# Reordered attention start, first score maximum, q-transpose copies, input-norm transposes and layer-end hand-off in a two-layer encoder kernel

A Trainium2 kernel in raw Bass, reviewed for correctness before it was run.

## The reference

~~~python
import math
import jax, jax.numpy as jnp
from jax import lax
import numpy as np
D_MODEL = 1024
BATCH = 1
SEQ = 256
DEPTH = 2
N_HEADS = 16
N_KV_HEADS = 4
HEAD_DIM = D_MODEL // N_HEADS
KV_GROUP = N_HEADS // N_KV_HEADS
QKV_DIM = (N_HEADS + 2 * N_KV_HEADS) * HEAD_DIM
SCALE = HEAD_DIM ** -0.5
GRID_W = 64
ROPE_THETA = 10000.0
ROPE_AXIS_DIM = HEAD_DIM // 2
Q_BLOCK = 128
WINDOW = 128
N_MIXERS = 2
N_REL_BUCKETS = 32
REL_MAX_DIST = 128
N_GROUPS = 4
EXPERTS_PER_GROUP = 4
N_EXPERTS = N_GROUPS * EXPERTS_PER_GROUP
TOP_K_IN_GROUP = 2
D_EXPERT = D_MODEL // 2
NORM_EPS = 1e-6
NEG_INF = -1e30
kernel_name = 'hybrid_axial_window_gqa_hier_moe_encoder'
def rmsnorm(x, g):
    xf = x.astype(jnp.float32)
    y = xf * lax.rsqrt(jnp.mean(xf * xf, axis=-1, keepdims=True) + NORM_EPS)
    return (y * g.astype(jnp.float32)).astype(x.dtype)
def rope_tables(pos):
    half = ROPE_AXIS_DIM // 2
    freqs = ROPE_THETA ** (-(jnp.arange(half, dtype=jnp.float32) * 2.0 / ROPE_AXIS_DIM))
    ang = pos.astype(jnp.float32)[:, None] * freqs[None, :]
    return jnp.cos(ang), jnp.sin(ang)
def apply_rope_1d(x, cos, sin):
    half = x.shape[-1] // 2
    xf = x.astype(jnp.float32)
    x1, x2 = xf[..., :half], xf[..., half:]
    c = cos[None, :, None, :]
    s = sin[None, :, None, :]
    return jnp.concatenate([x1 * c - x2 * s, x2 * c + x1 * s], axis=-1).astype(x.dtype)
def apply_axial_rope(x, row_cs, col_cs):
    xr = apply_rope_1d(x[..., :ROPE_AXIS_DIM], *row_cs)
    xc = apply_rope_1d(x[..., ROPE_AXIS_DIM:], *col_cs)
    return jnp.concatenate([xr, xc], axis=-1)
def t5_bucket(rel):
    nb = N_REL_BUCKETS // 2
    max_exact = nb // 2
    ret = jnp.where(rel > 0, nb, 0)
    n = jnp.abs(rel)
    large = max_exact + (jnp.log(jnp.maximum(n, 1).astype(jnp.float32) / max_exact)
                         / math.log(REL_MAX_DIST / max_exact) * (nb - max_exact)).astype(jnp.int32)
    large = jnp.minimum(large, nb - 1)
    return ret + jnp.where(n < max_exact, n, large)
def global_attention(q, k, v):
    B, S = q.shape[0], q.shape[1]
    nb = S // Q_BLOCK
    qb = q.reshape(B, nb, Q_BLOCK, N_KV_HEADS, KV_GROUP, HEAD_DIM).transpose(1, 0, 2, 3, 4, 5)
    def block(qblk):
        s = jnp.einsum('bqhgd,bkhd->bhgqk', qblk, k, preferred_element_type=jnp.float32) * SCALE
        p = jax.nn.softmax(s, axis=-1)
        return jnp.einsum('bhgqk,bkhd->bqhgd', p.astype(v.dtype), v)
    o = lax.map(block, qb)
    return o.transpose(1, 0, 2, 3, 4, 5).reshape(B, S, N_HEADS * HEAD_DIM)
def _band(t, nb):
    tb = t.reshape(nb, Q_BLOCK, N_KV_HEADS, HEAD_DIM)
    tp = jnp.pad(tb, ((1, 1), (0, 0), (0, 0), (0, 0)))
    return jnp.concatenate([tp[:-2], tp[1:-1], tp[2:]], axis=1)
def window_attention(q, k, v, rel_bias, sink):
    B, S = q.shape[0], q.shape[1]
    nb = S // Q_BLOCK
    rel = jnp.arange(3 * Q_BLOCK)[None, :] - Q_BLOCK - jnp.arange(Q_BLOCK)[:, None]
    bias = rel_bias.astype(jnp.float32)[:, t5_bucket(rel)]
    bias = bias.reshape(N_KV_HEADS, KV_GROUP, Q_BLOCK, 3 * Q_BLOCK)
    key_pos = jnp.arange(nb)[:, None] * Q_BLOCK + jnp.arange(3 * Q_BLOCK)[None, :] - Q_BLOCK
    valid = (jnp.abs(rel) <= WINDOW)[None] & ((key_pos >= 0) & (key_pos < S))[:, None, :]
    sink_f = sink.astype(jnp.float32).reshape(1, N_KV_HEADS, KV_GROUP, 1, 1)
    def one_seq(args):
        qs, ks, vs = args
        qb = qs.reshape(nb, Q_BLOCK, N_KV_HEADS, KV_GROUP, HEAD_DIM)
        kb, vb = _band(ks, nb), _band(vs, nb)
        s = jnp.einsum('nqhgd,nkhd->nhgqk', qb, kb, preferred_element_type=jnp.float32) * SCALE
        s = jnp.where(valid[:, None, None], s + bias[None], NEG_INF)
        sink_col = jnp.broadcast_to(sink_f, s.shape[:-1] + (1,))
        p = jax.nn.softmax(jnp.concatenate([s, sink_col], axis=-1), axis=-1)[..., :-1]
        o = jnp.einsum('nhgqk,nkhd->nqhgd', p.astype(vs.dtype), vb)
        return o.reshape(S, N_HEADS * HEAD_DIM)
    return lax.map(one_seq, (q, k, v))
def hier_moe(x, w_group, w_expert, w1, w3, w2):
    B, S, D = x.shape
    t = x.reshape(B * S, D)
    g_prob = jax.nn.softmax(jnp.einsum('td,dg->tg', t, w_group, preferred_element_type=jnp.float32), axis=-1)
    g_top, g_idx = lax.top_k(g_prob, 1)
    e_logits = jnp.einsum('td,de->te', t, w_expert, preferred_element_type=jnp.float32)
    e_logits = e_logits.reshape(-1, N_GROUPS, EXPERTS_PER_GROUP)
    e_in = jnp.einsum('tge,tg->te', e_logits, jax.nn.one_hot(g_idx[:, 0], N_GROUPS, dtype=jnp.float32))
    e_top, e_idx = lax.top_k(e_in, TOP_K_IN_GROUP)
    e_w = jax.nn.softmax(e_top, axis=-1) * g_top
    expert_id = g_idx * EXPERTS_PER_GROUP + e_idx
    combine = jnp.einsum('tk,tke->te', e_w, jax.nn.one_hot(expert_id, N_EXPERTS, dtype=jnp.float32)).astype(t.dtype)
    y = jnp.zeros_like(t)
    for e in range(N_EXPERTS):
        h = jax.nn.silu(t @ w1[e]) * (t @ w3[e])
        y = y + combine[:, e:e + 1] * (h @ w2[e])
    return y.reshape(B, S, D)
def setup_inputs(seed: int = 0) -> dict:
    key = jax.random.key(seed)
    ks = jax.random.split(key, 16)
    f32 = jnp.float32
    nrm = lambda k, shape, scale: jax.random.normal(k, shape, f32) * scale
    return {
        'x': nrm(ks[0], (BATCH, SEQ, D_MODEL), 1.0),
        'ln_mix': 1.0 + nrm(ks[1], (DEPTH, D_MODEL), 0.02),
        'w_qkv': nrm(ks[2], (DEPTH, D_MODEL, QKV_DIM), D_MODEL ** -0.5),
        'q_norm': 1.0 + nrm(ks[3], (DEPTH, HEAD_DIM), 0.02),
        'k_norm': 1.0 + nrm(ks[4], (DEPTH, HEAD_DIM), 0.02),
        'w_o': nrm(ks[5], (DEPTH, N_HEADS * HEAD_DIM, D_MODEL), (N_HEADS * HEAD_DIM) ** -0.5),
        'rel_bias': nrm(ks[6], (N_HEADS, N_REL_BUCKETS), 0.5),
        'sinks': nrm(ks[7], (DEPTH // N_MIXERS, N_HEADS), 0.5),
        'ln_ffn': 1.0 + nrm(ks[8], (DEPTH, D_MODEL), 0.02),
        'w_group': nrm(ks[9], (DEPTH, D_MODEL, N_GROUPS), D_MODEL ** -0.5),
        'w_expert': nrm(ks[10], (DEPTH, D_MODEL, N_EXPERTS), D_MODEL ** -0.5),
        'w1': nrm(ks[11], (DEPTH, N_EXPERTS, D_MODEL, D_EXPERT), D_MODEL ** -0.5),
        'w3': nrm(ks[12], (DEPTH, N_EXPERTS, D_MODEL, D_EXPERT), D_MODEL ** -0.5),
        'w2': nrm(ks[13], (DEPTH, N_EXPERTS, D_EXPERT, D_MODEL), D_EXPERT ** -0.5),
    }
def reference(x, ln_mix, w_qkv, q_norm, k_norm, w_o, rel_bias, sinks, ln_ffn, w_group, w_expert, w1, w3, w2):
    B, S, _ = x.shape
    rows_n = S // GRID_W
    rows = jnp.repeat(jnp.arange(rows_n), GRID_W)
    cols = jnp.tile(jnp.arange(GRID_W), rows_n)
    row_cs = rope_tables(rows)
    col_cs = rope_tables(cols)
    nq = N_HEADS * HEAD_DIM
    nk = N_KV_HEADS * HEAD_DIM
    for i in range(DEPTH):
        h = rmsnorm(x, ln_mix[i])
        qkv = h @ w_qkv[i]
        q = rmsnorm(qkv[..., :nq].reshape(B, S, N_HEADS, HEAD_DIM), q_norm[i])
        k = rmsnorm(qkv[..., nq:nq + nk].reshape(B, S, N_KV_HEADS, HEAD_DIM), k_norm[i])
        v = qkv[..., nq + nk:].reshape(B, S, N_KV_HEADS, HEAD_DIM)
        if i % N_MIXERS == 0:
            q = apply_axial_rope(q, row_cs, col_cs)
            k = apply_axial_rope(k, row_cs, col_cs)
            o = global_attention(q, k, v)
        else:
            o = window_attention(q, k, v, rel_bias, sinks[i // N_MIXERS])
        x = x + o @ w_o[i]
        x = x + hier_moe(rmsnorm(x, ln_ffn[i]), w_group[i], w_expert[i], w1[i], w3[i], w2[i])
    return x
_drawn_inputs = setup_inputs
def setup_inputs(seed=0):
    import zlib
    import numpy as np
    out = dict(_drawn_inputs(seed))
    spreads = {}
    factors = {'ln_mix': 8.0, 'q_norm': 3.485, 'k_norm': 8.0, 'sinks': 8.0}
    for name, (base, spread) in spreads.items():
        noise = np.random.default_rng([zlib.crc32(name.encode()), seed]).standard_normal(out[name].shape)
        drawn = base * np.exp(spread * noise) if base else spread * noise
        out[name] = __import__('jax').numpy.asarray(drawn.astype(out[name].dtype))
    for name, factor in factors.items():
        out[name] = (out[name] * factor).astype(out[name].dtype)
    return out
~~~

## The kernel before

This version passed the check below.

Parts that the change does not touch are left out, as marked.

~~~python
from contextlib import ExitStack
import concourse.bass as bass
import numpy as np
from concourse import mybir
F32 = mybir.dt.float32
I32 = mybir.dt.int32
ALU = mybir.AluOpType
ACT = mybir.ActivationFunctionType
AX = mybir.AxisListType.X
P = 128
D = 1024
SEQ = 256
TT = SEQ // P
KB = D // P
DEPTH = 2
HEADS, KV_HEADS, HD = 16, 4, 64
NQ, NKV = HEADS * HD, KV_HEADS * HD
QKV = NQ + 2 * NKV
SCALE = HD ** -0.5
EPS = 1e-6
NEG = -1e30
WINDOW = 128
BUCKETS = 32
GROUPS, PER_GROUP = 4, 4
EXPERTS = GROUPS * PER_GROUP
DE = 512
FB = DE // P
PAIRS = EXPERTS // 2
SLOTS = 64
ROUNDS = SEQ // SLOTS
UNIT = 4096
LOGITS = GROUPS + EXPERTS
REL = 2 * SEQ
STEPS = 2 * TT
SLICES = 2 * STEPS
DUOS = 2 * SLICES
# ... lines 37 to 60 left out
def encoder(nc, x, ln_mix, w_qkv, q_norm, k_norm, w_o, rel_bias, sinks, ln_ffn, w_group, w_expert,
            w1, w3, w2, table, spread, out):
    with ExitStack() as ctx:
        def sb(name, shape, dt=F32):
            return ctx.enter_context(nc.sbuf_tensor(name, shape, dt))
        def sem(name):
            return ctx.enter_context(nc.semaphore(name))
        x_sb = sb("x_sb", [P, TT, D])
        ring = sb("ring", [P, 6, UNIT])
        attw = sb("attw", [P, 5, UNIT])
        work = sb("work", [P, UNIT])
        TABLE = table.shape[1]
        consts = sb("consts", [P, TABLE])
        ones = sb("ones", [P, P])
        ropet = sb("ropet", [P, 2, 2, TT, HD])
        wr = sb("wr", [P, KB, LOGITS])
        gqk = sb("gqk", [P, DEPTH, 2, HD])
        gains = sb("gains", [P, 2 * DEPTH, KB])
        sink = sb("sink", [P, HEADS])
        stat = sb("stat", [P, 70])
        posm = sb("posm", [P, TT, EXPERTS])
        comb = sb("comb", [P, TT, EXPERTS])
        flag = sb("flag", [P, DEPTH], I32)
        ps = ctx.enter_context(nc.psum_tensor("ps", [P, 8, 512], F32))
        bias_dram = nc.dram_tensor("bias_rows", (HEADS, REL), F32, kind="Internal").ap()
        o = 0
        ident, o = consts[:, o:o + P], o + P
        flip, o = consts[:, o:o + P], o + P
        before, o = consts[:, o:o + P], o + P
        slot_no, o = consts[:, o:o + SLOTS], o + SLOTS
        group_no, o = consts[:, o:o + EXPERTS], o + EXPERTS
        rope_raw = consts[:, o:TABLE].rearrange("p (w t a s) -> p w t a s", w=2, t=TT, a=2)
        def ring_w13(which, e):
            return ring[:, 2 * which + e, :].rearrange("p (k f) -> p k f", k=KB)
        def ring_w2(e):
            return ring[:, 4 + e, :].rearrange("p (k f) -> p k f", k=FB)
        wqkv = [attw[:, u, :].rearrange("p (k f) -> p k f", k=KB) for u in range(3)]
# ... lines 98 to 106 left out
        pT = [attw[:, 0, o:o + 1024].rearrange("p (c t q) -> p c t q", c=2, t=TT) for o in (2048, 1024)]
        qT = attw[:, 1, 0:2048].rearrange("p (a t j q) -> p a t j q", a=2, t=TT, j=4)
        prob = attw[:, 1, 2048:4096].rearrange("p (b h k) -> p b h k", b=4, h=2)
        xT = work[:, 0:2048].rearrange("p (k t) -> p k t", k=KB)
# ... lines 111 to 128 left out
        top_at = work[:, 3840:3840 + 8 * 2 * TT].bitcast(mybir.dt.uint32)
        ssq, ms, root, rstd = stat[:, 0:2], stat[:, 2:4], stat[:, 4:6], stat[:, 6:8]
        ms_r2 = stat[:, 8:10]
        hs, hm, hr, hrq = (stat[:, 10 + 8 * n:18 + 8 * n] for n in range(4))
        mx, nb, sm, sd, se, rc, rs = (stat[:, 42 + 4 * n:46 + 4 * n].rearrange("p (b h) -> p b h", b=2) for n in range(7))
        x_landed = [sem(f"x_landed{tt}") for tt in range(TT)]
        table_landed, small_landed = sem("table_landed"), sem("small_landed")
# ... lines 136 to 138 left out
        wo_landed = sem("wo_landed")
        even_landed = [sem(f"even_landed{u}") for u in range(5)]
        odd_landed = [sem(f"odd_landed{u}") for u in range(5)]
        last_landed = sem("last_landed")
        bias_written, out_written = sem("bias_written"), sem("out_written")
        bias_landed = [sem(f"bias_landed{b}") for b in range(4)]
        consts_set, gains_turned, gains_ready = sem("consts_set"), sem("gains_turned"), sem("gains_ready")
        bias_made, bias_copied, rope_ready = sem("bias_made"), sem("bias_copied"), sem("rope_ready")
        squared, ms_ready, root_ready, rstd_ready = sem("squared"), sem("ms_ready"), sem("root_ready"), sem("rstd_ready")
        xt_done, xt_copied = sem("xt_done"), sem("xt_copied")
        qkv_done, sq_done, hms_ready, hroot_ready = sem("qkv_done"), sem("sq_done"), sem("hms_ready"), sem("hroot_ready")
        qkn_ready, turned, turn_copied = sem("qkn_ready"), sem("turned"), sem("turn_copied")
        scored, max_ready, exp_done, p_ready = sem("scored"), sem("max_ready"), sem("exp_done"), sem("p_ready")
        pt_done, pt_copied, pv_done, o_copied = sem("pt_done"), sem("pt_copied"), sem("pv_done"), sem("o_copied")
        wo_done, attn_added = sem("wo_done"), sem("attn_added")
        logits_done, exp_in, exp_out, sel_ready = sem("logits_done"), sem("exp_in"), sem("exp_out"), sem("sel_ready")
        pos_done, routed, flag_ready = sem("pos_done"), sem("routed"), sem("flag_ready")
        moe_out_dve, moe_out_act = sem("moe_out_dve"), sem("moe_out_act")
        dve_step, act_step = sem("dve_step"), sem("act_step")
        class MoeSems:
            def __init__(self, tag, credit):
                self.pg_built = sem(tag + "pg_built")
                self.pc_built = sem(tag + "pc_built")
                self.gathered = sem(tag + "gathered")
                self.xg_copied = sem(tag + "xg_copied")
                self.pc_turned = sem(tag + "pc_turned")
                self.pct_copied = sem(tag + "pct_copied")
                self.w1_used = sem(tag + "w1_used")
                self.w3_used = sem(tag + "w3_used")
                self.silu_done = sem(tag + "silu_done")
                self.h_ready = sem(tag + "h_ready")
                self.ht_done = sem(tag + "ht_done")
                self.ht_copied = sem(tag + "ht_copied")
                self.w2_used = sem(tag + "w2_used")
                self.y0_copied = sem(tag + "y0_copied")
                self.y1_copied = sem(tag + "y1_copied")
                self.scattered = sem(tag + "scattered")
                self.credit = credit
        main = MoeSems("m_", 0)
        extra = [MoeSems(f"x{L}_", 1) for L in range(DEPTH)]
        extra_landed = [sem(f"extra_landed{L}") for L in range(DEPTH)]
        SMALL = 16 * 5
# ... lines 181 to 188 left out
        def _(sp):
# ... lines 190 to 212 left out
            def load_over(L, i, load_pair, mine, others, done, others_done):
                n = PAIRS * L + i + 1
                sp.wait_ge(main.w1_used, n)
                load_pair(L, i + 2, (0,))
                sp.wait_ge(others[4], others_done)
                load_pair(L, i + 2, (1,))
                sp.wait_ge(main.w3_used, n)
                load_pair(L, i + 2, (2,))
                sp.wait_ge(mine[1], done)
                load_pair(L, i + 2, (3,))
                sp.wait_ge(main.w2_used, 2 * n)
                load_pair(L, i + 2, (4,))
            xv = x.rearrange("b (t p) d -> p (b t) d", p=P)
# ... lines 226 to 238 left out
            for L in range(DEPTH):
# ... lines 240 to 250 left out
                if L + 1 < DEPTH:
                    sp.wait_ge(main.w1_used, n)
                    load_wqkv(L + 1, 0)
                    load_wqkv(L + 1, 1)
                    sp.wait_ge(main.w3_used, n)
                    load_wqkv(L + 1, 2)
                    load_wo(L + 1, 0)
                    sp.wait_ge(main.w2_used, 2 * n)
                    load_wo(L + 1, 1)
                with sp.If(more_rounds(sp, L)):
                    with sp.Fori(0, ROUNDS - 1) as r:
                        with sp.Fori(0, PAIRS) as i:
                            sp.wait_ge(extra[L].w2_used, r * (2 * PAIRS) + 2 * i + 1)
                            for u in range(6):
                                load_unit(L, i, u, extra_landed[L])
                    sp.wait_ge(extra[L].scattered, (ROUNDS - 1) * PAIRS)
                if L + 1 < DEPTH:
                    load_even(L + 1, 0, range(5))
# ... lines 269 to 278 left out
        def _(pool):
# ... lines 280 to 282 left out
            for L in range(DEPTH):
                for w, g in enumerate((q_norm, k_norm)):
                    pool.dma_start(gqk[:, L, w, :], g[L:L + 1, :].broadcast_to([P, HD])).then_inc(small_landed, 16)
            pool.dma_start(sink[:, :], sinks.broadcast_to([P, HEADS])).then_inc(small_landed, 16)
# ... lines 287 to 291 left out
            pool.wait_ge(qkn_ready, 6 * (DEPTH - 1))
            for u in range(DUOS):
                s, b = divmod(u, 4)
                tt, a = divmod(s, 2)
                c, jj = b % 2, b // 2
                h = 8 * a + 4 * c + 2 * jj
                if u >= 4:
                    pool.wait_ge(max_ready, DUOS + u - 3)
                start = h * REL + P - P * tt
                tile = bass.AP(tensor=bias_dram.tensor, offset=start, ap=[[1, P], [REL, 2], [1, SEQ]])
                pool.dma_start(bias_sb[b], tile).then_inc(bias_landed[b], 16)
        @block.scalar
        def _(act):
# ... lines 305 to 323 left out
            for L in range(DEPTH):
                square_x(2 * L)
                if L == 0:
                    act.wait_ge(bias_made, 1)
                    act.copy(bias_rows, ps[0:HEADS, 3, 0:REL]).then_inc(bias_copied, 1)
                for g in range(6):
                    nh = KV_HEADS if g < 2 else 8
                    act.wait_ge(qkv_done, 6 * L + g + 1)
                    if g == 0:
                        act.wait_ge(rstd_ready, 2 * L + 1)
                    if L == 0 and g == 0:
                        act.wait_ge(bias_written, 16)
                    if 6 * L + g:
                        act.wait_ge(hms_ready, 6 * L + g)
                    act.activation(sq[:, 0:nh * HD], ps[:, g, 0:nh * HD], ACT.Square).then_inc(sq_done, 1)
                    act.wait_ge(hms_ready, 6 * L + g + 1)
                    act.activation(hr[:, 0:nh], hm[:, 0:nh], ACT.Sqrt).then_inc(hroot_ready, 1)
                    if g == 3:
                        act.wait_ge(turned, 5 * L + 1)
                        act.copy(kT.rearrange("p a t -> p (a t)"), ps[:, 6, :]).then_inc(turn_copied, 1)
                    if g == 4:
                        act.wait_ge(turned, 5 * L + 2)
                        act.copy(qT[:, 0, 0].rearrange("p j q -> p (j q)"), ps[:, 7, :]).then_inc(turn_copied, 1)
                for n, (a, tt) in enumerate(((0, 1), (1, 0), (1, 1))):
                    act.wait_ge(turned, 5 * L + 3 + n)
                    act.copy(qT[:, a, tt].rearrange("p j q -> p (j q)"), ps[:, 6 + n % 2, :]).then_inc(turn_copied, 1)
                def copy_probs(u):
                    v, c = divmod(u, 2)
                    act.wait_ge(pt_done, DUOS * L + u + 1)
                    if v >= 2:
                        act.wait_ge(pv_done, SLICES * L + v - 1)
                    act.copy(pT[v % 2][:, c],
                             ps[:, 4 + u % 2, :].rearrange("p (t q) -> p t q", t=TT)).then_inc(pt_copied, 1)
                for u in range(DUOS):
                    act.wait_ge(max_ready, DUOS * L + u + 1)
                    if u >= 4:
                        act.wait_ge(pt_done, DUOS * L + u - 3)
                    for h in range(2):
                        src, scale = (ps[:, u % 4, 256 * h:256 * h + 256], SCALE) if L == 0 else (prob[:, u % 4, h, :], 1.0)
                        last = act.activation(prob[:, u % 4, h, :], src, ACT.Exp, bias=nb[:, u % 2, h:h + 1],
                                              scale=scale, accum_out=sm[:, u % 2, h:h + 1])
                    if L == 1:
                        last = act.activation(se[:, u % 2, :], sd[:, u % 2, :], ACT.Exp)
                    last.then_inc(exp_done, 1)
                    if u >= 2:
                        copy_probs(u - 2)
                copy_probs(DUOS - 2)
                copy_probs(DUOS - 1)
                square_x(2 * L + 1)
                for n in range(2):
                    act.wait_ge(exp_in, 2 * L + n + 1)
                    if n == 0:
                        act.activation(rt[8][:, 0:TT * GROUPS], rt[8][:, 0:TT * GROUPS], ACT.Exp).then_inc(exp_out, 1)
                    else:
                        act.activation(rt[9][:, 0:TT], rt[9][:, 0:TT], ACT.Exp).then_inc(exp_out, 1)
                def moe_pair(m, R, i, load_last=False):
                    n = PAIRS * R + i
                    act.wait_ge(m.w1_used, n + 1)
                    act.activation(h_sb, ps[:, 6, :], ACT.Silu).then_inc(m.silu_done, 1)
                    act.wait_ge(m.ht_done, n + 1)
                    act.copy(hT.rearrange("p k s -> p (k s)"), ps[:, 6, :]).then_inc(m.ht_copied, 1)
                    act.wait_ge(m.pc_turned, n + 1)
                    act.copy(pcT.rearrange("p t c -> p (t c)"), ps[:, 5, 0:TT * P]).then_inc(m.pct_copied, 1)
                    act.wait_ge(m.w2_used, 2 * n + 2 + m.credit)
                    if load_last:
                        act.dma_start(ring_w2(1), w2v[L, 2 * i + 3]).then_inc(last_landed, 16)
                    act.copy(y_sb[:, 512:1024], ps[:, 5, :]).then_inc(m.y1_copied, 1)
                with act.Fori(0, PAIRS - 1) as i:
                    moe_pair(main, L, i, load_last=True)
                moe_pair(main, L, PAIRS - 1)
                with act.If(more_rounds(act, L)):
                    with act.Fori(0, ROUNDS - 1) as r:
                        with act.Fori(0, PAIRS) as i:
                            moe_pair(extra[L], r, i)
                    act.wait_ge(extra[L].scattered, (ROUNDS - 1) * PAIRS)
                act.wait_ge(main.scattered, PAIRS * (L + 1))
                for half in range(2):
                    act.copy(x_sb[:, 1, 512 * half:512 * half + 512], ps[:, 2 + half, :]).then_inc(moe_out_act, 1)
        @block.vector
        def _(dve):
            steps = [0]
            def step(ins):
                steps[0] += 1
                ins.then_inc(dve_step, 1)
                dve.wait_ge(dve_step, steps[0])
            dve.memset(ones[:, :], 1.0)
            dve.memset(rel_t[BUCKETS:BUCKETS + 1, :], NEG).then_inc(consts_set, 1)
            dve.wait_ge(gains_turned, 1)
            dve.tensor_copy(gains.rearrange("p n k -> p (n k)"), ps[:, 0, 0:2 * DEPTH * KB]).then_inc(gains_ready, 1)
# ... lines 413 to 431 left out
            def inverse_rms(n):
                dve.wait_ge(root_ready, n + 1)
                dve.reciprocal(rstd, root).then_inc(rstd_ready, 1)
                dve.wait_ge(rstd_ready, n + 1)
            def copy_xt(n, only=None):
                for tt in range(TT) if only is None else [only]:
                    for kh in range(2):
                        dve.wait_ge(xt_done, 4 * n + 2 * tt + kh + 1)
                        g = gains[:, n // 2 + DEPTH * (n % 2), 4 * kh:4 * kh + 4].unsqueeze(2).broadcast_to([P, 4, P])
                        dve.tensor_tensor(xT[:, 4 * kh:4 * kh + 4, P * tt:P * tt + P],
                                          ps[:, 4 + 2 * tt + kh, :].rearrange("p (k q) -> p k q", k=4), g,
                                          ALU.mult).then_inc(xt_copied, 1)
            def head_norm(L, g):
                tt, part = g % 2, g // 2
                nh = KV_HEADS if part == 0 else 8
                w = nh * HD
                dve.wait_ge(sq_done, 6 * L + g + 1)
                step(dve.tensor_reduce(hs[:, 0:nh], sq[:, 0:w].rearrange("p (h d) -> p h d", h=nh), AX, ALU.add))
                dve.tensor_scalar(hm[:, 0:nh], hs[:, 0:nh], ms_r2[:, tt:tt + 1], EPS, ALU.mult, ALU.add).then_inc(hms_ready, 1)
                dve.wait_ge(hroot_ready, 6 * L + g + 1)
                step(dve.reciprocal(hrq[:, 0:nh], hr[:, 0:nh]))
                step(dve.tensor_scalar(hs[:, 0:nh], hrq[:, 0:nh], rstd[:, tt:tt + 1], None, ALU.mult))
                heads = lambda ap: ap[:, 0:w].rearrange("p (h d) -> p h d", h=nh)
                step(dve.tensor_tensor(heads(t0), heads(ps[:, g, :]), hs[:, 0:nh].unsqueeze(2).broadcast_to([P, nh, HD]), ALU.mult))
                if part == 0:
                    dve.wait_ge(qkv_done, 6 * L + 2)
                    dve.tensor_scalar(vv[:, tt, :], ps[:, g, 256:512], rstd[:, tt:tt + 1], None, ALU.mult)
                    dst = kn[:, tt, :].rearrange("p (h d) -> p h d", h=nh)
                    shaped = lambda ap: ap[:, 0:w].rearrange("p (h d) -> p h d", h=nh)
                else:
                    slot = 2 * (part - 1) + tt
                    if slot >= 2:
                        dve.wait_ge(turned, 5 * L + slot)
                    dst = qn[:, slot % 2, :].rearrange("p (j c d) -> p c j d", j=4, c=2)
                    shaped = lambda ap: ap[:, 0:w].rearrange("p (c j d) -> p c j d", j=4, c=2)
                which = 0 if part else 1
                if L == 0:
                    C, S = ropet[:, which, 0, tt, :], ropet[:, which, 1, tt, :]
                    step(dve.tensor_tensor(heads(t1), heads(t0), C.unsqueeze(1).broadcast_to([P, nh, HD]), ALU.mult))
                    split = lambda ap: ap[:, 0:w].rearrange("p (h a f s) -> p h a f s", h=nh, a=2, f=2)
                    Sf = S.rearrange("p (a f s) -> p a f s", a=2, f=2)
                    for f in range(2):
# ... lines 474 to 478 left out
                else:
# ... lines 480 to 485 left out
                    ins.then_inc(qkn_ready, 1)
            def duo_max(L, u):
                bank = ps[:, u % 4, :].rearrange("p (h k) -> p h k", h=2)
                dve.wait_ge(scored, DUOS * L + u + 1)
                if L == 0:
                    step(dve.tensor_reduce(mx[:, u % 2, :], bank, AX, ALU.max))
                    dve.tensor_scalar(nb[:, u % 2, :], mx[:, u % 2, :], -SCALE, None, ALU.mult).then_inc(max_ready, 1)
                    return
                s, b = divmod(u, 4)
                h0 = 8 * (s % 2) + 4 * (b % 2) + 2 * (b // 2)
                dve.wait_ge(bias_landed[b], 16 * (s + 1))
                if u >= 4:
                    dve.wait_ge(pt_done, DUOS * L + u - 3)
                for h in range(2):
                    ins = dve.tensor_tensor_reduce(prob[:, b, h, :], bank[:, h, :], bias_sb[b][:, h, :], SCALE,
# ... lines 501 to 503 left out
                dve.tensor_scalar(nb[:, u % 2, :], mx[:, u % 2, :], -1.0, None, ALU.mult).then_inc(max_ready, 1)
            def duo_scale(L, u):
                dve.wait_ge(exp_done, DUOS * L + u + 1)
                total = sm[:, u % 2, :]
                if L == 1:
# ... lines 509 to 513 left out
                ins.then_inc(p_ready, 1)
                dve.wait_ge(p_ready, DUOS * L + u + 1)
            def copy_o(L, s):
                tt, a = divmod(s, 2)
                dve.wait_ge(pv_done, SLICES * L + 2 * s + 2)
                dve.tensor_copy(oT[:, 4 * a:4 * a + 4, P * tt:P * tt + P],
                                ps[:, 6 + s % 2, :].rearrange("p (j q) -> p j q", j=4)).then_inc(o_copied, 1)
            E = EXPERTS
# ... lines 522 to 561 left out
            def place(L):
# ... lines 563 to 565 left out
                step(dve.tensor_scalar(posm[:, :, 0:E], posm[:, :, 0:E], -1.0, None, ALU.add))
                build_gather(main, 0)
                step(dve.tensor_reduce(oh_sum, ps[:, 7, 2 * E:4 * E].rearrange("p (t w) -> p w t", t=TT), AX, ALU.add))
                step(dve.tensor_reduce(sum_g[:, 0:1], oh_sum, AX, ALU.max))
# ... lines 570 to 595 left out
            def copy_gathered(L, m, n, half):
                dve.wait_ge(m.gathered, 2 * n + half + 1)
                g = gains[:, L + DEPTH, 4 * half:4 * half + 4].unsqueeze(2).broadcast_to([P, 4, P])
                dve.tensor_tensor(xg[:, 4 * half:4 * half + 4, :], ps[:, 7 - half, :].rearrange("p (k s) -> p k s", k=4), g,
                                  ALU.mult).then_inc(m.xg_copied, 1)
            def moe_pair(L, m, R, i, last=False):
                n = PAIRS * R + i
                if not last:
                    dve.wait_ge(m.gathered, 2 * n + 2)
                    build_gather(m, i + 1)
                build_combine(m, i)
                dve.wait_ge(m.silu_done, n + 1)
                dve.wait_ge(m.w3_used, n + 1)
                dve.tensor_tensor(h_sb, h_sb, ps[:, 7, :], ALU.mult).then_inc(m.h_ready, 1)
                if not last:
                    copy_gathered(L, m, n + 1, 0)
                dve.wait_ge(m.w2_used, 2 * n + 1 + m.credit)
                dve.tensor_copy(y_sb[:, 0:512], ps[:, 4, :]).then_inc(m.y0_copied, 1)
                if not last:
                    copy_gathered(L, m, n + 1, 1)
            def moe_round(L, m, R):
                for half in range(2):
                    copy_gathered(L, m, PAIRS * R, half)
                with dve.Fori(0, PAIRS - 1) as i:
                    moe_pair(L, m, R, i)
                moe_pair(L, m, R, PAIRS - 1, last=True)
            for L in range(DEPTH):
                mean_square(2 * L)
                copy_xt(2 * L)
                inverse_rms(2 * L)
                step(dve.scalar_tensor_tensor(ms_r2, rstd, 1.0 / HD, rstd, ALU.mult, ALU.mult))
                if L == 0:
                    make_rotary_tables()
                for g in range(6):
                    head_norm(L, g)
                for u in range(DUOS):
                    duo_max(L, u)
                    if u:
                        duo_scale(L, u - 1)
                    if u >= 8 and u % 4 == 0:
                        copy_o(L, u // 4 - 2)
                duo_scale(L, DUOS - 1)
                copy_o(L, STEPS - 2)
                copy_o(L, STEPS - 1)
                for n in range(4):
                    tt, half = divmod(n, 2)
                    dve.wait_ge(wo_done, 4 * L + n + 1)
                    xs = x_sb[:, tt, 512 * half:512 * half + 512]
                    dve.tensor_tensor(xs, xs, ps[:, n, :], ALU.add).then_inc(attn_added, 1)
                    if n == 3:
                        copy_xt(2 * L + 1, 0)
                mean_square(2 * L + 1)
                copy_xt(2 * L + 1, 1)
                choose(L)
                inverse_rms(2 * L + 1)
                weigh_choice_in(L)
                place(L)
                weigh_choice(L)
                moe_round(L, main, L)
                dve.wait_ge(main.scattered, PAIRS * (L + 1))
                with dve.If(more_rounds(dve, L)):
                    m = extra[L]
                    with dve.Fori(0, ROUNDS - 1) as r:
                        dve.tensor_scalar(posm[:, :, :], posm[:, :, :], -float(SLOTS), None, ALU.add).then_inc(m.pg_built, 1)
                        dve.wait_ge(m.pg_built, (PAIRS + 1) * r + 1)
                        build_gather(m, 0)
                        moe_round(L, m, r)
                        dve.wait_ge(m.scattered, PAIRS * r + PAIRS)
                for half in range(2):
                    dve.tensor_copy(x_sb[:, 0, 512 * half:512 * half + 512], ps[:, half, :]).then_inc(moe_out_dve, 1)
        @block.tensor
        def _(pe):
            def turn_x(n, only=None):
                for tt in range(TT) if only is None else [only]:
                    if n == 0:
                        pe.wait_ge(x_landed[tt], 16)
                    elif n % 2:
                        pe.wait_ge(attn_added, 4 * (n // 2) + 2 * tt + 2)
                    elif tt == 0:
                        pe.wait_ge(moe_out_dve, n)
                    else:
                        pe.wait_ge(moe_out_act, n)
                    for kh in range(2):
                        for k in range(4):
                            c = (4 * kh + k) * P
                            last = pe.transpose(ps[:, 4 + 2 * tt + kh, P * k:P * k + P], x_sb[:, tt, c:c + P], ident)
# ... lines 682 to 687 left out
            for L in range(DEPTH):
                order = ident if L == 0 else flip
                turn_x(2 * L)
                if L == 0:
                    pe.wait_ge(gains_ready, 2)
                    pe.wait_ge(consts_set, 1)
                    pe.wait_ge(spread_landed, 16)
                    pe.matmul(ps[0:HEADS, 3, 0:REL], rel_t, spread_sb, start=True, stop=True).then_inc(bias_made, 1)
                for g in range(6):
                    part, tt = divmod(g, 2)
                    pe.wait_ge(xt_copied, 8 * L + 2 * tt + 2)
                    if g in (4, 5):
                        pe.wait_ge(xt_copied, 8 * L + 4)
                    if L == 0 and g == 3:
                        pe.wait_ge(bias_copied, 1)
                    if part:
                        pe.wait_ge(wq_landed[part - 1], 16 * (L + 1))
                    for k in range(KB):
                        if part == 0 and k % 4 == 0:
                            pe.wait_ge(wkv_landed[k // 4], 16 * (L + 1))
                        last = pe.matmul(ps[:, g, :], xT[:, k, P * tt:P * tt + P], wqkv[part][:, k, :],
                                         start=(k == 0), stop=(k == KB - 1))
                    last.then_inc(qkv_done, 1)
                    if g == 3:
                        pe.wait_ge(xt_copied, 8 * L + 4)
                        pe.wait_ge(qkn_ready, 6 * L + 2)
                        for a in range(2):
                            for t in range(TT):
                                last = pe.transpose(ps[:, 6, 256 * a + P * t:256 * a + P * t + P],
                                                    kn[:, t, P * a:P * a + P], ident)
                        last.then_inc(turned, 1)
                    if g == 4:
                        pe.wait_ge(qkn_ready, 6 * L + 3)
                        for j in range(4):
                            last = pe.transpose(ps[:, 7, P * j:P * j + P], qn[:, 0, P * j:P * j + P], order)
                        last.then_inc(turned, 1)
                def turn_q(n):
                    pe.wait_ge(qkn_ready, 6 * L + 3 + n)
                    pe.wait_ge(turn_copied, 5 * L + n)
                    for j in range(4):
                        last = pe.transpose(ps[:, 7 - n % 2, P * j:P * j + P], qn[:, n % 2, P * j:P * j + P], order)
                    last.then_inc(turned, 1)
                def scores(v):
                    tt, a, jj = v // 4, v // 2 % 2, v % 2
                    if v < 2:
                        pe.wait_ge(turn_copied, 5 * L + 2)
                        pe.wait_ge(qkn_ready, 6 * L + 2 + 2 * v)
                    else:
                        pe.wait_ge(exp_done if L == 0 else max_ready, DUOS * L + 2 * v - 2)
                    if v == 2:
                        pe.wait_ge(turn_copied, 5 * L + 5)
                    for h in range(2):
                        for c in range(2):
                            last = pe.matmul(ps[:, 2 * jj + c, 256 * h:256 * h + 256],
                                             qT[HD * c:HD * c + HD, a, tt, 2 * jj + h, :],
                                             kT[HD * c:HD * c + HD, a, :], start=True, stop=True,
                                             tile_position=(HD * c, 0))
                            if h:
                                last.then_inc(scored, 1)
                def turn_probs(u):
                    pe.wait_ge(p_ready, DUOS * L + u + 1)
                    if u >= 2:
                        pe.wait_ge(pt_copied, DUOS * L + u - 1)
                    for t in range(TT):
                        for h in range(2):
# ... lines 753 to 755 left out
                def weigh(v):
                    s, jj = divmod(v, 2)
                    a = s % 2
                    pe.wait_ge(pt_copied, DUOS * L + 2 * v + 2)
                    if s >= 2:
                        pe.wait_ge(o_copied, STEPS * L + s - 1)
# ... lines 762 to 768 left out
                def project(n):
                    tt, half = divmod(n, 2)
                    for b in range(KB):
                        last = pe.matmul(ps[:, n, :], oT[:, b, P * tt:P * tt + P], wo[:, b, 512 * half:512 * half + 512],
# ... lines 773 to 786 left out
                pe.wait_ge(wo_landed, 64 * (L + 1))
                pe.wait_ge(exp_done if L == 0 else max_ready, DUOS * (L + 1))
                pe.wait_ge(o_copied, STEPS * L + 2)
                project(0)
# ... lines 791 to 798 left out
                def seed(tt):
                    for half in range(2):
                        pe.matmul(ps[:, 2 * tt + half, :], ident, x_sb[:, tt, 512 * half:512 * half + 512], start=True, stop=True)
                seed(0)
                pe.wait_ge(wr_landed, 32 * (L + 1))
# ... lines 804 to 807 left out
                                         start=(k == 0), stop=(k == KB - 1))
                last.then_inc(logits_done, 1)
                seed(1)
                pe.wait_ge(sel_ready, L + 1)
                sel = rt[7][:, 0:TT * EXPERTS].rearrange("p (t w) -> p t w", t=TT)
                E = EXPERTS
                sel_row = sel.rearrange("p t w -> p (t w)")
                pe.matmul(ps[:, 7, 0:2 * E], before, sel_row, start=True, stop=False)
                pe.matmul(ps[:, 7, E:2 * E], ones[:, :], sel[:, 0, :], start=False, stop=True)
                pe.matmul(ps[:, 7, 2 * E:4 * E], ones[:, :], sel_row, start=True, stop=True).then_inc(pos_done, 1)
                def gather(m, half):
                    for k in range(4):
                        c = (4 * half + k) * P
                        for tt in range(TT):
                            last = pe.matmul(ps[:, 7 - half, P * k:P * k + P], x_sb[:, tt, c:c + P],
                                             pg[:, tt].rearrange("p e s -> p (e s)"), start=(tt == 0), stop=(tt == TT - 1))
                    last.then_inc(m.gathered, 1)
                def scatter(m, n):
                    pe.wait_ge(m.y0_copied, n)
                    pe.wait_ge(m.y1_copied, n)
                    for tt in range(TT):
                        for half in range(2):
                            last = pe.matmul(ps[:, 2 * tt + half, :], pcT[:, tt, :], y_sb[:, 512 * half:512 * half + 512],
                                             start=False, stop=False, skip_group_check=True)
                    last.then_inc(m.scattered, 1)
                def moe_pair(m, R, i, built, landed, w13=ring_w13, w2=ring_w2, first=False, last_pair=False):
                    n = PAIRS * R + i
                    pe.wait_ge(m.xg_copied, 2 * n + 2)
                    for which, used in ((0, m.w1_used), (1, m.w3_used)):
                        landed(2 * which)
                        landed(2 * which + 1)
                        for k in range(KB):
                            for e in range(2):
                                last = pe.matmul(ps[SLOTS * e:SLOTS * e + SLOTS, 6 + which, :],
                                                 xg[:, k, SLOTS * e:SLOTS * e + SLOTS], w13(which, e)[:, k, :],
                                                 start=(k == 0), stop=(k == KB - 1), tile_position=(0, SLOTS * e))
                        last.then_inc(used, 1)
                    if not first:
                        scatter(m, n)
                    pe.wait_ge(m.h_ready, n + 1)
                    for k in range(FB):
                        last = pe.transpose(ps[:, 6, P * k:P * k + P], h_sb[:, P * k:P * k + P], ident)
# ... lines 850 to 860 left out
                    for half in range(2):
# ... lines 862 to 868 left out
                        if half == 0:
                            if not last_pair:
                                gather(m, 1)
                            pe.wait_ge(m.pct_copied, n + 1)
                pe.wait_ge(main.pg_built, PAIRS * L + 1)
                pe.wait_ge(flag_ready, L + 1)
                gather(main, 0)
                gather(main, 1)
                b0 = PAIRS * L
                def even_has(i, half_i):
                    return lambda u: pe.wait_ge(*((even_landed[u], 16 * half_i + 16 * (PAIRS // 2 * L + 1)) if u < 5 else
                                                  (last_landed, 16 * i + 16 * (b0 + 1))))
                def odd_has(i, half_i):
                    return lambda u: pe.wait_ge(*((odd_landed[u], 16 * half_i + 16 * (PAIRS // 2 * L + 1)) if u < 5 else
                                                  (last_landed, 16 * i + 16 * (b0 + 1))))
                moe_pair(main, L, 0, b0 + 1, even_has(0, 0), first=True)
                with pe.Fori(0, PAIRS // 2 - 1) as j:
                    moe_pair(main, L, 2 * j + 1, 2 * j + (b0 + 2), odd_has(2 * j + 1, j), odd_w13, odd_w2)
                    moe_pair(main, L, 2 * j + 2, 2 * j + (b0 + 3), even_has(2 * j + 2, j + 1))
                moe_pair(main, L, PAIRS - 1, b0 + PAIRS, odd_has(PAIRS - 1, PAIRS // 2 - 1), odd_w13, odd_w2, last_pair=True)
                scatter(main, PAIRS * (L + 1))
                with pe.If(more_rounds(pe, L)):
                    m = extra[L]
                    pe.transpose(ps[:, 7, 0:P], ident, ident).then_inc(m.w2_used, 1)
                    with pe.Fori(0, ROUNDS - 1) as r:
                        has = lambda i: (lambda u: pe.wait_ge(extra_landed[L], 96 * PAIRS * r + 96 * i + 96))
                        b0 = (PAIRS + 1) * r + 1
                        pe.wait_ge(m.pg_built, b0 + 1)
                        gather(m, 0)
                        gather(m, 1)
                        moe_pair(m, r, 0, b0 + 1, has(0), first=True)
                        with pe.Fori(1, PAIRS - 1) as i:
                            moe_pair(m, r, i, b0 + i + 1, has(i))
                        moe_pair(m, r, PAIRS - 1, b0 + PAIRS, has(PAIRS - 1), last_pair=True)
                        scatter(m, PAIRS * r + PAIRS)
_INS = ["x", "ln_mix", "w_qkv", "q_norm", "k_norm", "w_o", "rel_bias", "sinks", "ln_ffn", "w_group", "w_expert",
        "w1", "w3", "w2"]
def kernel(**inputs):
    import concourse.bacc as _bacc
    from concourse.bass_utils import run_bass_kernel_spmd as _run
    nc = _bacc.Bacc("TRN2", target_bir_lowering=False, num_devices=1)
    arrays, args = {}, []
    table, spread = shape_constants()
    for name, a in [(n, np.ascontiguousarray(inputs[n])) for n in _INS] + [("table", table), ("spread", spread)]:
        arrays[f"in_{name}_dram"] = a
        args.append(nc.dram_tensor(f"in_{name}_dram", a.shape, mybir.dt.from_np(a.dtype), kind="ExternalInput").ap())
    out = nc.dram_tensor("out_dram", (1, SEQ, D), F32, kind="ExternalOutput").ap()
# ... lines 916 to 919 left out
~~~

## The change

The change shortens the waits at phase boundaries. ScalarE warms the Exp table with a dummy activation and postpones the last q copy until after the first exponential, while VectorE computes the first score maximum inside the last head norm. VectorE also drains the first transposed x tile before it waits for the mean square. At the end of each layer it starts copying token tile 0 as soon as that tile's scatter matmuls finish, signalled by the new semaphore `tile_summed`.

~~~diff
--- before.py
+++ after.py
@@ -76,9 +76,9 @@
         wr = sb("wr", [P, KB, LOGITS])
         gqk = sb("gqk", [P, DEPTH, 2, HD])
         gains = sb("gains", [P, 2 * DEPTH, KB])
         sink = sb("sink", [P, HEADS])
-        stat = sb("stat", [P, 70])
+        stat = sb("stat", [P, 71])
         posm = sb("posm", [P, TT, EXPERTS])
         comb = sb("comb", [P, TT, EXPERTS])
         flag = sb("flag", [P, DEPTH], I32)
         ps = ctx.enter_context(nc.psum_tensor("ps", [P, 8, 512], F32))
@@ -152,8 +152,9 @@
         pt_done, pt_copied, pv_done, o_copied = sem("pt_done"), sem("pt_copied"), sem("pv_done"), sem("o_copied")
         wo_done, attn_added = sem("wo_done"), sem("attn_added")
         logits_done, exp_in, exp_out, sel_ready = sem("logits_done"), sem("exp_in"), sem("exp_out"), sem("sel_ready")
         pos_done, routed, flag_ready = sem("pos_done"), sem("routed"), sem("flag_ready")
+        tile_summed = sem("tile_summed")
         moe_out_dve, moe_out_act = sem("moe_out_dve"), sem("moe_out_act")
         dve_step, act_step = sem("dve_step"), sem("act_step")
         class MoeSems:
             def __init__(self, tag, credit):
@@ -343,11 +344,16 @@
                         act.copy(kT.rearrange("p a t -> p (a t)"), ps[:, 6, :]).then_inc(turn_copied, 1)
                     if g == 4:
                         act.wait_ge(turned, 5 * L + 2)
                         act.copy(qT[:, 0, 0].rearrange("p j q -> p (j q)"), ps[:, 7, :]).then_inc(turn_copied, 1)
-                for n, (a, tt) in enumerate(((0, 1), (1, 0), (1, 1))):
-                    act.wait_ge(turned, 5 * L + 3 + n)
-                    act.copy(qT[:, a, tt].rearrange("p j q -> p (j q)"), ps[:, 6 + n % 2, :]).then_inc(turn_copied, 1)
+                act.wait_ge(consts_set, 1)
+                act.activation(stat[:, 70:71], ones[:, 0:1], ACT.Exp)
+                def copy_q(n):
+                    a, tt = divmod(n, 2)
+                    act.wait_ge(turned, 5 * L + 2 + n)
+                    act.copy(qT[:, a, tt].rearrange("p j q -> p (j q)"), ps[:, 7 - n % 2, :]).then_inc(turn_copied, 1)
+                copy_q(1)
+                copy_q(2)
                 def copy_probs(u):
                     v, c = divmod(u, 2)
                     act.wait_ge(pt_done, DUOS * L + u + 1)
                     if v >= 2:
@@ -364,8 +370,10 @@
                                               scale=scale, accum_out=sm[:, u % 2, h:h + 1])
                     if L == 1:
                         last = act.activation(se[:, u % 2, :], sd[:, u % 2, :], ACT.Exp)
                     last.then_inc(exp_done, 1)
+                    if u == 0:
+                        copy_q(3)
                     if u >= 2:
                         copy_probs(u - 2)
                 copy_probs(DUOS - 2)
                 copy_probs(DUOS - 1)
@@ -452,8 +460,10 @@
                 step(dve.reciprocal(hrq[:, 0:nh], hr[:, 0:nh]))
                 step(dve.tensor_scalar(hs[:, 0:nh], hrq[:, 0:nh], rstd[:, tt:tt + 1], None, ALU.mult))
                 heads = lambda ap: ap[:, 0:w].rearrange("p (h d) -> p h d", h=nh)
                 step(dve.tensor_tensor(heads(t0), heads(ps[:, g, :]), hs[:, 0:nh].unsqueeze(2).broadcast_to([P, nh, HD]), ALU.mult))
+                if g == 5:
+                    duo_max(L, 0)
                 if part == 0:
                     dve.wait_ge(qkv_done, 6 * L + 2)
                     dve.tensor_scalar(vv[:, tt, :], ps[:, g, 256:512], rstd[:, tt:tt + 1], None, ALU.mult)
                     dst = kn[:, tt, :].rearrange("p (h d) -> p h d", h=nh)
@@ -619,20 +629,20 @@
                 with dve.Fori(0, PAIRS - 1) as i:
                     moe_pair(L, m, R, i)
                 moe_pair(L, m, R, PAIRS - 1, last=True)
             for L in range(DEPTH):
+                copy_xt(2 * L, 0)
                 mean_square(2 * L)
-                copy_xt(2 * L)
+                copy_xt(2 * L, 1)
                 inverse_rms(2 * L)
                 step(dve.scalar_tensor_tensor(ms_r2, rstd, 1.0 / HD, rstd, ALU.mult, ALU.mult))
                 if L == 0:
                     make_rotary_tables()
                 for g in range(6):
                     head_norm(L, g)
-                for u in range(DUOS):
+                for u in range(1, DUOS):
                     duo_max(L, u)
-                    if u:
-                        duo_scale(L, u - 1)
+                    duo_scale(L, u - 1)
                     if u >= 8 and u % 4 == 0:
                         copy_o(L, u // 4 - 2)
                 duo_scale(L, DUOS - 1)
                 copy_o(L, STEPS - 2)
@@ -651,17 +661,18 @@
                 weigh_choice_in(L)
                 place(L)
                 weigh_choice(L)
                 moe_round(L, main, L)
-                dve.wait_ge(main.scattered, PAIRS * (L + 1))
                 with dve.If(more_rounds(dve, L)):
                     m = extra[L]
+                    dve.wait_ge(main.scattered, PAIRS * (L + 1))
                     with dve.Fori(0, ROUNDS - 1) as r:
                         dve.tensor_scalar(posm[:, :, :], posm[:, :, :], -float(SLOTS), None, ALU.add).then_inc(m.pg_built, 1)
                         dve.wait_ge(m.pg_built, (PAIRS + 1) * r + 1)
                         build_gather(m, 0)
                         moe_round(L, m, r)
                         dve.wait_ge(m.scattered, PAIRS * r + PAIRS)
+                dve.wait_ge(tile_summed, L + 1)
                 for half in range(2):
                     dve.tensor_copy(x_sb[:, 0, 512 * half:512 * half + 512], ps[:, half, :]).then_inc(moe_out_dve, 1)
         @block.tensor
         def _(pe):
@@ -821,15 +832,17 @@
                         for tt in range(TT):
                             last = pe.matmul(ps[:, 7 - half, P * k:P * k + P], x_sb[:, tt, c:c + P],
                                              pg[:, tt].rearrange("p e s -> p (e s)"), start=(tt == 0), stop=(tt == TT - 1))
                     last.then_inc(m.gathered, 1)
-                def scatter(m, n):
+                def scatter(m, n, final=False):
                     pe.wait_ge(m.y0_copied, n)
                     pe.wait_ge(m.y1_copied, n)
                     for tt in range(TT):
                         for half in range(2):
                             last = pe.matmul(ps[:, 2 * tt + half, :], pcT[:, tt, :], y_sb[:, 512 * half:512 * half + 512],
                                              start=False, stop=False, skip_group_check=True)
+                        if final and tt == 0:
+                            last.then_inc(tile_summed, 1)
                     last.then_inc(m.scattered, 1)
                 def moe_pair(m, R, i, built, landed, w13=ring_w13, w2=ring_w2, first=False, last_pair=False):
                     n = PAIRS * R + i
                     pe.wait_ge(m.xg_copied, 2 * n + 2)
@@ -885,9 +898,9 @@
                 with pe.Fori(0, PAIRS // 2 - 1) as j:
                     moe_pair(main, L, 2 * j + 1, 2 * j + (b0 + 2), odd_has(2 * j + 1, j), odd_w13, odd_w2)
                     moe_pair(main, L, 2 * j + 2, 2 * j + (b0 + 3), even_has(2 * j + 2, j + 1))
                 moe_pair(main, L, PAIRS - 1, b0 + PAIRS, odd_has(PAIRS - 1, PAIRS // 2 - 1), odd_w13, odd_w2, last_pair=True)
-                scatter(main, PAIRS * (L + 1))
+                scatter(main, PAIRS * (L + 1), final=True)
                 with pe.If(more_rounds(pe, L)):
                     m = extra[L]
                     pe.transpose(ps[:, 7, 0:P], ident, ident).then_inc(m.w2_used, 1)
                     with pe.Fori(0, ROUNDS - 1) as r:
~~~

## The check

The check is the build for the chip, then a run in the instruction-level simulator with its race detector on. The run must end, and the outputs must be finite and agree with the reference within bounds. The ways it can end:

A. it passes
B. a data race: two accesses to the same memory (SBUF, PSUM or DRAM) that nothing orders, a PSUM bank conflict among them
C. a semaphore race: a wait that different increments can meet, or an increment or clear that is not ordered with a wait and can change what the wait sees
D. deadlock or hang: instructions wait on each other for ever, whether the build finds the cycle, the simulator stops, or the run times out
E. NaN or inf turns up in an output or on the way
F. wrong values: finite, but they differ from the reference by more than the check allows
G. a read of memory that was never written or still holds another tile's data, or an access out of bounds
H. the build refuses the kernel: no space, an operand or instruction that the hardware rules do not allow, or a check of the builder such as low-precision accumulation
I. the chip stops the program with an error

## The review, before the run

**First maximum inside `head_norm(L, 5)`.** This carries the main deadlock risk. `duo_max(L, 0)` waits for `scored >= 16L+1`, and VectorE raises `qkn_ready` to `6L+6` only afterwards. PE's `turn_q(3)` needs that `6L+6`, so `scores(0)` must precede `turn_q(3)` on PE.

The call order is in omitted lines. For v<2, though, `scores` waits only for `turn_copied 5L+2` and `qkn_ready 6L+2+2v`. Those waits would be redundant after `turn_q(3)`, which already needs `5L+3` and `6L+6`. The separate `if v == 2` wait for `5L+5` points the same way.

With that order, `scores(0)` needs only the kT copy, the first qT copy and the k norms. No cycle forms.

- **Banks:** `scores(0)` writes banks 0 and 1, whose last VectorE readers are head norms 0 and 1 (`qkn_ready 6L+2`). Bank 5 was consumed by the stepped t0 write.
- **L=1 writes:** `prob[:, 0]` lies in `attw[:, 1, 2048:]`, over wqkv[1]. VectorE has passed `sq_done 6L+6`, so all six projections are finished.
- **Bias:** `bias_landed[0] >= 16` comes from the first pool transfer. Its visible wait is `qkn_ready >= 6`, met in layer 0.
- **Count:** `range(1, DUOS)` plus the early call still gives 16 `max_ready` increments per layer.

**q copies.** `copy_q(1..3)` waits for `turned` at 5L+3, +4, +5 and reads banks 6, 7, 6, matching `ps[:, 7 - n % 2]` in `turn_q`.
- `turn_q(3)` reuses bank 6 after `turn_copied 5L+3`, which is `copy_q(1)`.
- `copy_q(3)` follows exp 0. It needs only `turn_q(3)`, which no exponential gates.
- `scores(2)` needs `turn_copied 5L+5`, and in layer 0 also two exponentials. ScalarE issues exp 0, `copy_q(3)`, exp 1, so both arrive.
- `weigh(0)` rewrites bank 6 after `pt_copied >= 2`, later in ScalarE order than `copy_q(3)`.

**Dummy Exp.** `stat` views end at column 69, so column 70 is private. `ones` is memset before the instruction that raises `consts_set`. Four more bytes per partition fit: the listed tensors leave several hundred bytes of 208 KiB.

**`tile_summed`.** The increment sits on the tt=0, half=1 scatter matmul, and PE completes in order, so banks 0 and 1 are final. PE then writes banks 2 and 3 while VectorE reads 0 and 1, so no bank is shared. There is one increment per layer against `L + 1`.
- **Extra rounds:** the `main.scattered` wait moves inside the If, and the last `m.scattered` wait covers all later additions to banks 0 and 1.
- **x_sb[:, 0]:** every gather of the main pass precedes the final scatter on PE, and the last `m.scattered` wait covers the gathers of the extra rounds, so the overwrite is ordered.
- **Flag:** the read for the If stays ordered, because PE waits for `flag_ready` before the gathers that VectorE has already waited on.
- **work reuse in the next layer:** `copy_xt(2, 0)` waits for `xt_done`, raised by transposes after the whole scatter. pcT and y_sb are no longer read then.

**Early `copy_xt(2L, 0)`.** PE's counts `8L+2` and `8L+4` are unchanged. The Square scratch presumably avoids xT, because `copy_xt(2L+1, 0)` already ran before its mean square.

**Least trusted place.** At layer 0, `copy_xt(0, 0)` reads `gains`, which VectorE itself wrote with `.then_inc(gains_ready, 1)`. The Trainium skill's VectorE page says the pipeline drain alone does not make a same-engine read-after-write safe.

`xt_done >= 1` does not imply `gains_ready`, since PE waits for that only after `turn_x`. The order therefore needs a VectorE wait in the omitted lines before the loop. The old version needed one too, unless `mean_square` held a stepped instruction. One affine operation from ssq to ms needs no step, and this code self-waits elsewhere (`rstd_ready`, `pg_built`), so an explicit wait is likely.

**Numerics.** Only order changes. The matmul accumulation sequence and the operands are the same.

Chances: A 0.77, B 0.11, C 0.02, D 0.05, E 0.01, F 0.02, G 0.01, H 0.01, I 0.00.

Forecast: A.

## The result

The version passed the check.

## An earlier try

An earlier version of this change read memory that it had not written, or went out of bounds:

~~~text
RuntimeError: Attempt to read data for sbuf tensor stat (id: 17) accessed memory that's uninitialized
~~~

From that version to this one:

~~~diff
--- before.py
+++ after.py
@@ -339,19 +339,20 @@
                     act.activation(sq[:, 0:nh * HD], ps[:, g, 0:nh * HD], ACT.Square).then_inc(sq_done, 1)
                     act.wait_ge(hms_ready, 6 * L + g + 1)
                     act.activation(hr[:, 0:nh], hm[:, 0:nh], ACT.Sqrt).then_inc(hroot_ready, 1)
                     if g == 3:
                         act.wait_ge(turned, 5 * L + 1)
                         act.copy(kT.rearrange("p a t -> p (a t)"), ps[:, 6, :]).then_inc(turn_copied, 1)
                     if g == 4:
                         act.wait_ge(turned, 5 * L + 2)
                         act.copy(qT[:, 0, 0].rearrange("p j q -> p (j q)"), ps[:, 7, :]).then_inc(turn_copied, 1)
-                act.activation(stat[:, 70:71], stat[:, 70:71], ACT.Exp, scale=0.0)
+                act.wait_ge(consts_set, 1)
+                act.activation(stat[:, 70:71], ones[:, 0:1], ACT.Exp)
                 def copy_q(n):
                     a, tt = divmod(n, 2)
                     act.wait_ge(turned, 5 * L + 2 + n)
                     act.copy(qT[:, a, tt].rearrange("p j q -> p (j q)"), ps[:, 7 - n % 2, :]).then_inc(turn_copied, 1)
                 copy_q(1)
                 copy_q(2)
                 def copy_probs(u):
                     v, c = divmod(u, 2)
                     act.wait_ge(pt_done, DUOS * L + u + 1)
~~~

## Which parts matter

Each of these was run through the same check:

- the change without its part at lines 347 to 368 (from `for n, (a, tt) in enumerate(((0, 1), (1, 0), (1, 1))):`) of the kernel before: passed the check
- the change without its part at lines 631 to 658 (from `for u in range(DUOS):`) of the kernel before: failed with a data race ("PsumBankConflict: PSUM bank conflict (core 0): DVE READ(ps) and the earlier Activation READ(ps) both use PSUM bank 0, partitions 0-31, and nothing orders them: the earlier instruction is Activation instruction #26 and engine DVE is only synchronized with Activation instructions through #21. Two engines may not access one 2048-byte PSUM bank within the same 32-partition quadrant at the same time, reads included and whether or not their bytes overlap (here partitions 0-127 on Activation and 0-127 on DVE): the bank is one single-ported RAM per partition and")

## Why

The full version passed, so the build succeeded, the run ended and the values agreed. The places below were the riskiest.

**First maximum, run exactly once per layer.** `if g == 5: duo_max(L, 0)` moves the first maximum into the last head norm, and `for u in range(1, DUOS):` removes it from the loop. One of the shown runs left out the change at lines 631 to 658, which restores `range(DUOS)`, while the call in `head_norm` stayed.

VectorE then ran `duo_max(L, 0)` twice. The first call raises `max_ready`, which frees ScalarE to read bank 0 for exponential 0. In layer 0 the second call waits only for `scored`, already met, before it reads bank 0 again.

That run failed with "DVE READ(ps) and the earlier Activation READ(ps) both use PSUM bank 0", which fits this pair. `max_ready` would also have counted 17 per layer against waits written for `DUOS * L + u + 1`. The same part holds the moved `main.scattered` wait. Restoring that wait before the If only adds a wait, so it does not explain a conflict on bank 0.

**No cycle through PE.** On VectorE, `duo_max(L, 0)` stands before the increment of `qkn_ready` to 6L+6, and it waits for `scored`. On PE, `turn_q(3)` waits for that 6L+6. `scores(0)` must therefore stand before `turn_q(3)` on PE. The call order is left out of the listing, but the run ended, so this order holds. `scores(0)` itself asks only for `turn_copied` 5L+2 and `qkn_ready` 6L+2. With the opposite order, PE would wait at `turn_q(3)` for VectorE, and VectorE at `duo_max` for a score that PE had not reached.

**q copies.** `copy_q(1..3)` waits for `turned` at 5L+3, 5L+4 and 5L+5 and reads banks 6, 7 and 6, the same values as the old loop. `copy_q(3)` comes after exponential 0, which needs only the early maximum. Besides `qkn_ready` 6L+6, `turn_q(3)` waits for `turn_copied` 5L+3, given by `copy_q(1)`, and for no exponential. The version without the part at lines 347 to 368 (old copy order, no dummy Exp) also passed, so the early maximum does not depend on the new copy order.

**Dummy Exp.** The earlier try read `stat[:, 70:71]` with `scale=0.0` and was refused as a read of uninitialised `stat`. Column 70 is new and the last view, `rs`, ends at column 69, so nothing had written it. On this float32 input a zero scale does not remove the read. The passing version reads `ones[:, 0:1]` after `act.wait_ge(consts_set, 1)`; `ones` is memset before the instruction that raises it. Column 70 is now only written.

**`tile_summed`.** The increment is outside the `half` loop, so `last` is the second matmul of tile 0. Banks 0 and 1 have then received all of the main pass's additions. PE goes on into banks 2 and 3 while VectorE copies banks 0 and 1. An increment on the half 0 matmul would leave bank 1 unordered (not run). If extra rounds run, the `main.scattered` wait inside the If and the final `m.scattered` wait cover the later additions.

**Not settled.** Nothing shown says whether any run took the extra-rounds branch. The line that orders the first read of `gains` in `copy_xt(0, 0)` after VectorE's own write of it is not visible. The early `copy_xt` and `tile_summed` were not left out separately.

## On a chip

Going by the Trainium skill's page "VectorE: DVE Perf Modes", a Vector instruction that reads what the previous one wrote can see stale data on silicon without a semaphore; whether that reaches the early read of `gains` depends on lines that the listing does not show. The page "ScalarE: Activation LUTs" puts a switch of table set at about 2.7 µs, so the dummy Exp may take that off the critical path, but a pass of the simulator measures no such gain.

## The review in hindsight

The forecast was right. The step that decided it was placing `scores(0)` before `turn_q(3)` from the waits: "Those waits would be redundant after `turn_q(3)`". That inference replaced the omitted call order, and the finished run agrees with it. The dummy Exp was also closed on the correct ground, that `ones` is written before `consts_set`; the earlier try failed on that very kind of read.

The review gave the loop bound one line, "`range(1, DUOS)` plus the early call still gives 16 `max_ready` increments per layer". The count is correct. The run with that part left out showed a second reason the bound matters: a repeated call reads bank 0 with nothing to order it after ScalarE's read.

The place named as least trusted, `gains`, raised no complaint, though the line that orders it is still unseen.

## What to carry to other kernels

When an iteration is peeled out of a loop and run earlier, check that the loop no longer runs it: a repeat can read a PSUM bank that its own first increment has already handed to another engine, and two reads are enough for a conflict. When a wait moves ahead of a signal that another engine needs, write out that engine's order and confirm that it produces what is awaited before it asks for the delayed signal. A dummy activation on a float32 input must still read memory that has been written, because there a scale of zero does not cancel the read.
